# A change to a kernel

A Trainium2 kernel in Tile. Each change is traced through the code before it is run; then its result is given, and at the end why.

## The reference

~~~python
import jax, jax.numpy as jnp
from jax import lax
import numpy as np
D_MODEL = 1024
BATCH = 1
SEQ = 2048
DEPTH = 2
HEAD_DIM = 64
N_HEADS_A = D_MODEL // HEAD_DIM
WIDTH_A = N_HEADS_A * HEAD_DIM
N_Q_HEADS_B = D_MODEL // HEAD_DIM
N_KV_HEADS_B = 4
GROUP_B = N_Q_HEADS_B // N_KV_HEADS_B
WIDTH_B = N_Q_HEADS_B * HEAD_DIM
KV_WIDTH_B = N_KV_HEADS_B * HEAD_DIM
WINDOW = 128
Q_BLOCK = 128
ROT_DIM = HEAD_DIM // 4
ROPE_THETA = 500000.0
EPS = 1e-6
N_A_LAYERS = DEPTH // 2
N_B_LAYERS = DEPTH - N_A_LAYERS
kernel_name = "yoco_fox_swa_sink_hybrid"
def rmsnorm(x, g):
    xf = x.astype(jnp.float32)
    y = xf * lax.rsqrt(jnp.mean(xf * xf, axis=-1, keepdims=True) + EPS)
    return (y * g.astype(jnp.float32)).astype(x.dtype)
def partial_rope(x, positions):
    x_rot, x_pass = x[..., :ROT_DIM], x[..., ROT_DIM:]
    half = ROT_DIM // 2
    inv_freq = jnp.power(jnp.float32(ROPE_THETA), -jnp.arange(0, ROT_DIM, 2, dtype=jnp.float32) / ROT_DIM)
    ang = positions.astype(jnp.float32)[:, None] * inv_freq[None, :]
    cos = jnp.cos(ang)[None, :, None, :]
    sin = jnp.sin(ang)[None, :, None, :]
    xr = x_rot.astype(jnp.float32)
    x1, x2 = xr[..., :half], xr[..., half:]
    rot = jnp.concatenate([x1 * cos - x2 * sin, x1 * sin + x2 * cos], axis=-1)
    return jnp.concatenate([rot.astype(x.dtype), x_pass], axis=-1)
def fox_attention(q, k, v, log_f):
    b, s, h, d = q.shape
    nb = s // Q_BLOCK
    scale = HEAD_DIM ** -0.5
    c = jnp.cumsum(log_f, axis=1)
    c_k = jnp.transpose(c, (0, 2, 1))
    q_blocks = jnp.moveaxis(q.reshape(b, nb, Q_BLOCK, h, d), 1, 0)
    c_blocks = jnp.moveaxis(c_k.reshape(b, h, nb, Q_BLOCK), 2, 0)
    k_pos = jnp.arange(s)
    def block(args):
        idx, qi, ci = args
        logits = jnp.einsum('bqhd,bkhd->bhqk', qi, k, preferred_element_type=jnp.float32) * scale
        logits = logits + ci[..., :, None] - c_k[..., None, :]
        q_pos = idx * Q_BLOCK + jnp.arange(Q_BLOCK)
        causal = k_pos[None, :] <= q_pos[:, None]
        logits = jnp.where(causal, logits, -jnp.inf)
        p = jax.nn.softmax(logits, axis=-1)
        return jnp.einsum('bhqk,bkhd->bqhd', p.astype(v.dtype), v)
    out = lax.map(block, (jnp.arange(nb), q_blocks, c_blocks))
    return jnp.moveaxis(out, 0, 1).reshape(b, s, h, d)
def swa_sink_attention(q, k, v, sinks):
    b, s, hq, d = q.shape
    hkv = k.shape[2]
    g = hq // hkv
    nb = s // WINDOW
    scale = HEAD_DIM ** -0.5
    qb = q.reshape(b, nb, WINDOW, hkv, g, d)
    pad = ((0, 0), (WINDOW, 0), (0, 0), (0, 0))
    kb = jnp.pad(k, pad).reshape(b, nb + 1, WINDOW, hkv, d)
    vb = jnp.pad(v, pad).reshape(b, nb + 1, WINDOW, hkv, d)
    k_band = jnp.concatenate([kb[:, :-1], kb[:, 1:]], axis=2)
    v_band = jnp.concatenate([vb[:, :-1], vb[:, 1:]], axis=2)
    logits = jnp.einsum('bnqhgd,bnkhd->bnhgqk', qb, k_band, preferred_element_type=jnp.float32) * scale
    diff = (jnp.arange(WINDOW)[:, None] + WINDOW) - jnp.arange(2 * WINDOW)[None, :]
    in_window = (diff >= 0) & (diff < WINDOW)
    k_abs = jnp.arange(nb)[:, None] * WINDOW + jnp.arange(2 * WINDOW)[None, :] - WINDOW
    valid = in_window[None] & (k_abs >= 0)[:, None, :]
    logits = jnp.where(valid[None, :, None, None], logits, -jnp.inf)
    sink = jnp.broadcast_to(sinks.astype(jnp.float32).reshape(1, 1, hkv, g, 1, 1), logits.shape[:-1] + (1,))
    probs = jax.nn.softmax(jnp.concatenate([logits, sink], axis=-1), axis=-1)[..., :-1]
    out = jnp.einsum('bnhgqk,bnkhd->bnqhgd', probs.astype(v.dtype), v_band)
    return out.reshape(b, s, hq, d)
def setup_inputs(seed: int = 0) -> dict:
    key = jax.random.key(seed)
    ks = jax.random.split(key, 20)
    f32 = jnp.float32
    in_a = 3 * WIDTH_A + N_HEADS_A + WIDTH_A
    in_b = WIDTH_B + WIDTH_B
    return {
        "x": jax.random.normal(ks[0], (BATCH, SEQ, D_MODEL), f32),
        "positions": jnp.arange(SEQ, dtype=jnp.int32),
        "norm_a_g": 1.0 + 0.02 * jax.random.normal(ks[1], (N_A_LAYERS, D_MODEL), f32),
        "w_in_a": jax.random.normal(ks[2], (N_A_LAYERS, D_MODEL, in_a), f32) * D_MODEL ** -0.5,
        "b_forget": 3.0 + 0.1 * jax.random.normal(ks[3], (N_A_LAYERS, N_HEADS_A), f32),
        "qnorm_a_g": 1.0 + 0.02 * jax.random.normal(ks[4], (N_A_LAYERS, HEAD_DIM), f32),
        "knorm_a_g": 1.0 + 0.02 * jax.random.normal(ks[5], (N_A_LAYERS, HEAD_DIM), f32),
        "w_out_a": jax.random.normal(ks[6], (N_A_LAYERS, WIDTH_A, D_MODEL), f32) * WIDTH_A ** -0.5,
        "kv_norm_g": 1.0 + 0.02 * jax.random.normal(ks[7], (D_MODEL,), f32),
        "w_kv": jax.random.normal(ks[8], (D_MODEL, 2 * KV_WIDTH_B), f32) * D_MODEL ** -0.5,
        "knorm_b_g": 1.0 + 0.02 * jax.random.normal(ks[9], (HEAD_DIM,), f32),
        "norm_b_g": 1.0 + 0.02 * jax.random.normal(ks[10], (N_B_LAYERS, D_MODEL), f32),
        "w_in_b": jax.random.normal(ks[11], (N_B_LAYERS, D_MODEL, in_b), f32) * D_MODEL ** -0.5,
        "qnorm_b_g": 1.0 + 0.02 * jax.random.normal(ks[12], (N_B_LAYERS, HEAD_DIM), f32),
        "sinks": 0.5 * jax.random.normal(ks[13], (N_B_LAYERS, N_Q_HEADS_B), f32),
        "w_out_b": jax.random.normal(ks[14], (N_B_LAYERS, WIDTH_B, D_MODEL), f32) * WIDTH_B ** -0.5,
    }
def reference(x, positions, norm_a_g, w_in_a, b_forget, qnorm_a_g, knorm_a_g, w_out_a,
              kv_norm_g, w_kv, knorm_b_g, norm_b_g, w_in_b, qnorm_b_g, sinks, w_out_b):
    b, s, _ = x.shape
    h = x
    k_shared = None
    v_shared = None
    for layer in range(DEPTH):
        if layer < N_A_LAYERS:
            i = layer
            u = rmsnorm(h, norm_a_g[i])
            proj = u @ w_in_a[i]
            q, k, v, f_logit, gate = jnp.split(
                proj, [WIDTH_A, 2 * WIDTH_A, 3 * WIDTH_A, 3 * WIDTH_A + N_HEADS_A], axis=-1)
            q = rmsnorm(q.reshape(b, s, N_HEADS_A, HEAD_DIM), qnorm_a_g[i])
            k = rmsnorm(k.reshape(b, s, N_HEADS_A, HEAD_DIM), knorm_a_g[i])
            v = v.reshape(b, s, N_HEADS_A, HEAD_DIM)
            log_f = jax.nn.log_sigmoid((f_logit + b_forget[i]).astype(jnp.float32))
            o = fox_attention(q, k, v, log_f).reshape(b, s, WIDTH_A)
            h = h + (o * jax.nn.silu(gate)) @ w_out_a[i]
        else:
            if layer == N_A_LAYERS:
                u_kv = rmsnorm(h, kv_norm_g)
                k_s, v_s = jnp.split(u_kv @ w_kv, [KV_WIDTH_B], axis=-1)
                k_shared = partial_rope(rmsnorm(k_s.reshape(b, s, N_KV_HEADS_B, HEAD_DIM), knorm_b_g), positions)
                v_shared = v_s.reshape(b, s, N_KV_HEADS_B, HEAD_DIM)
            j = layer - N_A_LAYERS
            u = rmsnorm(h, norm_b_g[j])
            q, gate = jnp.split(u @ w_in_b[j], [WIDTH_B], axis=-1)
            q = partial_rope(rmsnorm(q.reshape(b, s, N_Q_HEADS_B, HEAD_DIM), qnorm_b_g[j]), positions)
            o = swa_sink_attention(q, k_shared, v_shared, sinks[j]).reshape(b, s, WIDTH_B)
            h = h + (o * jax.nn.silu(gate)) @ w_out_b[j]
    return h
_drawn_inputs = setup_inputs
def setup_inputs(seed=0):
    import zlib
    import numpy as np
    out = dict(_drawn_inputs(seed))
    spreads = {}
    factors = {'norm_a_g': 8.0,
     'b_forget': 4.541,
     'qnorm_a_g': 8.0,
     'knorm_a_g': 8.0,
     'kv_norm_g': 8.0,
     'knorm_b_g': 8.0,
     'norm_b_g': 8.0,
     'qnorm_b_g': 8.0,
     'sinks': 200.0}
    for name, (base, spread) in spreads.items():
        noise = np.random.default_rng([zlib.crc32(name.encode()), seed]).standard_normal(out[name].shape)
        drawn = base * np.exp(spread * noise) if base else spread * noise
        out[name] = __import__('jax').numpy.asarray(drawn.astype(out[name].dtype))
    for name, factor in factors.items():
        out[name] = (out[name] * factor).astype(out[name].dtype)
    return out
~~~

## The kernel

This version passes the check below. Parts that the changes do not touch are left out, as marked.

~~~python
import math
from contextlib import ExitStack
from functools import partial
from itertools import cycle
import numpy as np
import concourse.bass as bass
import concourse.tile as tile
from concourse import mybir
from concourse._compat import with_exitstack
F32 = mybir.dt.float32
F32R = mybir.dt.float32r
BF16 = mybir.dt.bfloat16
I16 = mybir.dt.int16
I32 = mybir.dt.int32
AF = mybir.ActivationFunctionType
ALU = mybir.AluOpType
AX = mybir.AxisListType
PSUM = bass.MemoryType.PSUM
DRAM = bass.MemoryType.DRAM
P = 128
S = 2048
D = 1024
NTB = S // P
NDT = D // P
H = 16
HD = 64
NKV = 4
G = H // NKV
CH = 512
NCH = S // CH
EPS = 1e-6
NEG = -1e30
ROT = 16
THETA = 500000.0
V_LAG = 3
AHEAD = 13
SUM_LAG = 5
LOAD_AT = 7
PREP_AT = (284, 298)
RAW_AT = 302
KEPT = 2 * 3 * NDT
PAIRS_LOADED = 5
PAIRS_READY = 2
KV_LOAD_AT = 1
KV_SPLIT_AT = 3
NORM_AHEAD = 2
LOADED_AHEAD = 3
QK_LAG = 1
FACTOR_AT = 7
ROW_AT = 2
JOBS_AT = (0, 3, 6, 9)
MAX_AT = 5
EARLY = 24
REST_AT = 3
VECTORS_AT = 8
ANGLES_AT = 11
FORGET_AT = (1, 5, 8, 9, 10, 11)
T_LAG_B = 3
V_LAG_B = 4
O_LAG_B = 8
B_AHEAD = 8
B_LOAD_AT = 6
B_SPLIT_AT = 4
FEED_1 = 0
FEED_2 = 6
SLOTS = dict(big=8, st=4, wr=2, wh=9, wl=9, sq=2, qn=2, rows=1, rot=1, ro1=1, ro2=2)
BANKS = dict(b2=3, pa=1, pb=1)
BANKS_B = dict(b2=2, fl=1, pa=2, pb=1)
BANKS_ATT = dict(sc=3, mx=1, pa=1, pb=1, ac=1)
def r_(ap):
    return ap.bitcast(F32R)
def f_(ap):
    return ap.bitcast(F32)
class Pairs:
    def __init__(self, trunk, w):
        self.t, self.w = trunk, w
        self.tiles, self.raws, self.W, self.Y = {}, {}, {}, {}
        self.loaded = self.ready = 0
    def load(self, s, tags=("wh", "wl", "wh", "wl")):
        self.tiles[s] = [self.t.sb(tag, [P, CH]) for tag in tags]
        self.t.gated_load(s // NDT, s % NDT, self.tiles[s])
        self.loaded = s + 1
    def prepare(self, s):
        if s % 4 == 0:
            self.Y[s // 4] = self.t.sb("big", [P, 4, 2, CH], F32R)
        self.t.gated(self.y(s), self.tiles.pop(s))
        self.ready = s + 1
    def y(self, s):
        return self.Y[s // 4][:, s % 4]
    def weight_load(self, p, to=None):
        self.raws[p] = self.t.sb("st", [P, D]) if to is None else to
        self.t.nc.sync.dma_start(out=self.raws[p], in_=self.w[p * P : (p + 1) * P, :])
    def weight_split(self, p):
        nc = self.t.nc
        if p % 2 == 0:
            both = self.t.sb("big", [P, 2, 2, D], F32R)
            self.W[p], self.W[p + 1] = both[:, 0], both[:, 1]
        h, lo = (self.W[p][:, k] for k in range(2))
        raw = self.raws.pop(p)
        nc.scalar.copy(h, raw)
        nc.vector.tensor_tensor(lo, raw, f_(h), ALU.subtract)
    def step(self, s):
        while self.loaded < min(s + PAIRS_LOADED + 1, NCH * NDT):
            self.load(self.loaded)
        if self.ready < min(s + PAIRS_READY + 1, NCH * NDT):
            self.prepare(self.ready)
        if s + PAIRS_READY < NDT:
            self.weight_split(s + PAIRS_READY)
        if s + NDT // 2 < NDT:
            self.weight_load(s + NDT // 2)
class Trunk:
    def __init__(self, ctx, tc, a, out):
        self.ctx, self.tc, self.nc, self.a, self.out = ctx, tc, tc.nc, a, out
        dr = ctx.enter_context(tc.tile_pool(name="dram", bufs=1, space=DRAM))
        self.d = {
            name: dr.tile(shape, F32, name=name, tag=name)
# ... lines 117 to 135 left out
        self.const = ctx.enter_context(tc.tile_pool(name="const", bufs=1))
        self.mem = ctx.enter_context(tc.tile_pool(name="mem", bufs=1))
# ... lines 138 to 140 left out
    def sb(self, tag, shape, dt=F32, bufs=None):
        return self.mem.tile(shape, dt, name=tag, tag=tag, bufs=bufs or SLOTS[tag])
    def psum(self, banks):
        if self.acc_open is not None:
            self.acc_open.__exit__(None, None, None)
            self.acc_open = None
        if banks is not None:
            self.banks = banks
            self.acc_open = self.tc.tile_pool(
                name="acc", bufs=1, space=PSUM, reuse_waits="tile"
            )
            self.acc = self.acc_open.__enter__()
    def ps(self, tag, shape):
        return self.acc.tile(shape, F32, name=tag, tag=tag, bufs=self.banks[tag])
    def constants(self):
        nc, cp, a = self.nc, self.const, self.a
        def select(view, src, pattern, base, cm, fill):
            nc.gpsimd.affine_select(
                out=view, in_=src, pattern=pattern, compare_op=ALU.is_ge,
                fill=fill, base=base, channel_multiplier=cm,
            )
        def tile_(name, shape, dt=F32):
            return cp.tile(shape, dt, name=name, tag=name)
        self.ones = tile_("ones", [P, P])
        nc.gpsimd.memset(self.ones, 1.0)
        self.tri = tile_("tri", [P, P])
        select(self.tri, self.ones, [[1, P]], 0, -1, 0.0)
        self.ident = tile_("ident", [P, P])
        select(self.ident, self.tri, [[-1, P]], 0, 1, 0.0)
        self.fold = tile_("fold", [P, 32])
        nc.vector.tensor_tensor(self.fold, self.ident[:, :32], self.ident[:, 32:64], ALU.add)
        for c in (64, 96):
            nc.vector.tensor_tensor(self.fold, self.fold, self.ident[:, c : c + 32], ALU.add)
        nc.vector.tensor_single_scalar(self.fold, self.fold, 2.0, ALU.mult)
        self.identb = tile_("identb", [P, P], BF16)
        nc.vector.tensor_copy(self.identb, self.ident)
        self.mask_s = tile_("mask_s", [P, 2, P], BF16)
        nc.gpsimd.memset(self.mask_s, 0.0)
        for i in range(2):
            select(self.mask_s[:, i], self.mask_s[:, i], [[1, P]], 0, -1, NEG)
        self.band = tile_("band", [P, 2, P], BF16)
        nc.gpsimd.memset(self.band[:, 0], 0.0)
        select(self.band[:, 0, :], self.band[:, 0, :], [[-1, P]], 0, 1, NEG)
        nc.vector.tensor_tensor(self.band[:, 1], self.tri, self.ident, ALU.subtract)
        self.loads = []
        warm = tile_("warm", [P, 1])
        nc.scalar.activation(warm, self.ones[:, :1], AF.Sqrt)
        def vector(name, n, views):
            t = tile_(name, [P, n])
            for rows, src in views:
                self.loads.append((t[rows], src))
            return t
        def column(name, src, n):
            return vector(name, n, [(slice(0, P), src.rearrange("(t p) -> p t", p=P))])
        def pair_column(name, src):
            col = src.rearrange("(p o) -> p o", o=1)
            return vector(name, 1, [(slice(0, HD), col), (slice(HD, P), col)])
        def row(name, src, n):
            return vector(name, n, [(slice(0, P), src.to_broadcast([P, n]))])
        self.g_a = column("g_a", a["norm_a_g"][0], NDT)
        self.bf = row("bf", a["b_forget"], H)
# ... lines 202 to 209 left out
    def load_vectors(self, loads):
        for t, src in loads:
            self.tc.keep_in_program_order(
                self.nc.sync.dma_start(out=t, in_=src, allow_slow_non_contiguous=True)
            )
    def vectors(self):
        nc = self.nc
        self.load_vectors(self.loads[1:])
        for t in (self.g_qb, self.g_kb):
            for s in range(2):
                nc.vector.memset(t[s * HD : s * HD + ROT, :], 1.0)
        nc.vector.tensor_single_scalar(self.g_qb, self.g_qb, HD**-0.5, ALU.mult)
    def angles(self):
        nc, a = self.nc, self.a
        sh = [P, NTB, 8]
        pi = self.sb("sq", [P, NTB], I32)
        self.tc.keep_in_program_order(
            nc.sync.dma_start(
# ... lines 228 to 230 left out
        )
        pf = self.sb("qn", [P, NTB])
        nc.vector.tensor_copy(pf, pi)
        inv = np.power(
# ... lines 235 to 240 left out
        nc.vector.tensor_scalar(
            k, ang, float(np.float32(1.0 / (2.0 * math.pi))), magic, ALU.mult, ALU.add
        )
        nc.vector.tensor_single_scalar(k, k, magic, ALU.subtract)
        c1 = 6.28125
        c2 = float(np.float32(round((2 * math.pi - c1) * 2.0**20) / 2.0**20))
        c3 = float(np.float32(2 * math.pi - c1 - c2))
        for c in (c1, c2, c3):
            nc.vector.scalar_tensor_tensor(ang, k, -c, ang, ALU.mult, ALU.add)
        cst = self.const.tile([P, 2, NTB, 8], F32, name="cossin", tag="cossin")
        cs, sn = cst[:, 0], cst[:, 1]
        lim = 3.1415925
        nc.vector.tensor_scalar(sn, ang, lim, -lim, ALU.min, ALU.max)
        nc.vector.tensor_single_scalar(cs, sn, -1.0, ALU.mult)
        nc.vector.tensor_tensor(cs, cs, sn, ALU.max)
        nc.vector.tensor_scalar(cs, cs, -1.0, float(np.float32(math.pi / 2)), ALU.mult, ALU.add)
        nc.scalar.activation(cst, cst, AF.Sin)
        self.cs, self.sn = cs, sn
    def rotary(self, g):
        nc = self.nc
        t = self.sb("rot", [P, 2, NTB, ROT])
        C, T = t[:, 0], t[:, 1]
        def gb(lo):
            return g[:, lo : lo + 8].unsqueeze(1).to_broadcast([P, NTB, 8])
        nc.vector.tensor_tensor(C[:, :, :8], self.cs, gb(0), ALU.mult)
        nc.vector.tensor_tensor(C[:, :, 8:], self.cs, gb(8), ALU.mult)
        nc.vector.scalar_tensor_tensor(T[:, :, :8], self.sn, -1.0, gb(8), ALU.mult, ALU.mult)
        nc.vector.tensor_tensor(T[:, :, 8:], self.sn, gb(0), ALU.mult)
        return C, T
    def flip(self, out, in_):
        return self.nc.tensor.transpose(out, in_, self.ident)
    def rstd(self, sm, n, count, ss=None, out=None):
        nc = self.nc
        ss_, v, r, t = (sm[:, i, :n] for i in range(4))
        ss = ss_ if ss is None else ss
        nc.vector.tensor_scalar(v, ss, 1.0 / count, EPS, ALU.mult, ALU.add)
        nc.scalar.activation(t, v, AF.Sqrt)
        nc.vector.reciprocal(r, t)
        nc.vector.tensor_tensor(t, r, r, ALU.mult)
        nc.vector.scalar_tensor_tensor(t, t, -0.5, v, ALU.mult, ALU.mult)
        out = r if out is None else out
        nc.vector.scalar_tensor_tensor(out, t, 1.5, r, ALU.add, ALU.mult)
        return out
    def load_block(self, src, tb):
        xt = self.sb("wr" if tb % 2 and tb < NTB - 4 else "st", [P, D])
        if len(src.shape) == 4:
            self.nc.sync.dma_start(out=xt.rearrange("p (c t) -> p c t", t=P), in_=src[tb])
        else:
            self.nc.sync.dma_start(out=xt, in_=src[tb * P : (tb + 1) * P, :])
        return xt
    def split_block(self, xt, turned, uh, ul):
        nc = self.nc
        if turned:
            u = xt.rearrange("p (c t) -> p c t", t=P)
        else:
            u = self.ps("b2", [P, NDT, P])
            for dt in range(NDT):
                self.flip(u[:, dt, :], xt[:, dt * P : (dt + 1) * P])
        nc.scalar.copy(uh, u)
        nc.vector.tensor_tensor(ul, u, f_(uh), ALU.subtract)
    def block_squares(self, xt):
        nc = self.nc
        nc.scalar.activation(xt, xt, AF.Square)
        sums = self.sb("ro2", [P, P])
        nc.vector.tensor_reduce(sums, xt.rearrange("p (c t) -> p t c", t=P), AX.X, ALU.add)
        return sums
    def block_sums(self, both, tb):
        nc = self.nc
        ps = self.ps("pa", [P, 2])
        for i, sums in enumerate(both):
            self.tc.keep_in_program_order(
                nc.tensor.matmul(
                    ps[:, i : i + 1], sums, self.ones[:, :1], start=True, stop=True
                )
            )
        return ps
    def rstd_row(self, r, i):
        nc = self.nc
        ps = self.ps("pa", [NTB, P])
        self.tc.keep_in_program_order(self.flip(ps, r))
        row = self.sb("ro1", [NTB, P])
        nc.vector.tensor_single_scalar(row, ps, 0.5 if i else 1.0, ALU.mult)
        nc.sync.dma_start(out=self.d["rr"][i].rearrange("(b t) -> b t", t=P), in_=row)
# ... lines 324 to 359 left out
    def weights_ahead(self, src, g, hs, ls):
        raws = {}
        for i in range(KV_SPLIT_AT - KV_LOAD_AT + NDT // 2):
# ... lines 363 to 376 left out
            yield
    def split_weight(self, h, lo, raw, gain):
        nc = self.nc
        return (
            nc.scalar.activation(h, raw, AF.Copy, scale=gain),
            nc.vector.scalar_tensor_tensor(lo, raw, gain, f_(h), ALU.mult, ALU.subtract),
        )
    def qk_norm(self, ps, nh, tb, rope, r0):
# ... lines 385 to 394 left out
        if rope is not None:
            C, T = rope
            t1, t2 = self.sb("ro1", [P, nh, ROT]), self.sb("ro2", [P, nh, ROT])
            def bc(tab, lo, n):
                return tab[:, tb, lo : lo + n].unsqueeze(1).to_broadcast([P, nh, n])
            nc.vector.tensor_tensor(t1, qn[:, :, :ROT], bc(C, 0, ROT), ALU.mult)
# ... lines 401 to 404 left out
    def qk_transpose(self, qn, nh, gain, stage, t0, tag):
        nc = self.nc
        np_ = nh // 2
        tps = self.ps(tag, [P, np_, P])
        qf = qn.rearrange("p h d -> p (h d)")
        for j in range(np_):
            self.flip(tps[:, j, :], qf[:, j * P : (j + 1) * P])
        hv, lv = (s[:, :, t0 : t0 + P] for s in stage)
        nc.scalar.activation(r_(hv), tps, AF.Copy, scale=gain)
        nc.vector.scalar_tensor_tensor(r_(lv), tps, gain, hv, ALU.mult, ALU.subtract)
    def qk_store(self, stage, dst, p0, np_, t0, w, hi_first):
        view = dst.rearrange("(p s) r t -> s r p t", s=2)
        for which, t in enumerate(stage):
            r0 = 0 if hi_first == (which == 0) else HD
            for s in range(2):
                self.nc.sync.dma_start(
                    out=view[s, r0 : r0 + HD, p0 : p0 + np_, t0 : t0 + w],
                    in_=t[s * HD : (s + 1) * HD],
                )
    def v_tile(self, ps, nh, dst, r0):
        nc = self.nc
        st = self.sb("sq" if nh <= 4 else "st", [P, nh, P])
        pv = ps.rearrange("p (h d) -> p h d", d=HD)
        nc.scalar.activation(r_(st[:, :, :HD]), pv, AF.Copy, scale=r0)
        nc.vector.scalar_tensor_tensor(
            r_(st[:, :, HD:]), pv, r0, st[:, :, :HD], ALU.mult, ALU.subtract
        )
        nc.sync.dma_start(out=dst, in_=st)
    def factor_rows(self, i, ch):
        rows = self.sb("rows", [P, CH])
        self.nc.sync.dma_start(
            out=rows,
            in_=self.d["rr"][i : i + 1, ch * CH : (ch + 1) * CH].to_broadcast([P, CH]),
        )
        return rows
    def to_row(self, m, row):
        nc = self.nc
        for j in range(4):
            nc.sync.dma_start(
                out=f_(row[:, j * P : (j + 1) * P]), in_=f_(m[:, j : j + 1]),
                allow_slow_non_contiguous=True,
            )
# ... lines 447 to 451 left out
        def parts(tb):
            ch, t0 = divmod(tb * P, CH)
            if ch not in uh:
                uh[ch] = self.sb("big", [P, NDT, CH], F32R)
                ul[ch] = self.sb("big", [P, NDT, CH], F32R)
            return (u[ch][:, :, t0 : t0 + P] for u in (uh, ul))
        def load(tb):
            blocks[tb] = xt = self.load_block(src, tb)
            if not turned:
                _, junk = parts(tb)
                if tb % 2 == 0:
                    small[tb] = self.sb("sm", [P, 4, 8], bufs=4)
                ss = small[tb // 2 * 2][:, 0, tb % 2 : tb % 2 + 1]
                nc.scalar.activation(
                    junk, xt.rearrange("p (c t) -> p c t", t=P), AF.Square, accum_out=ss
                )
        def fetch(n, loads=()):
            while done[0] < min(n, NTB):
                load(done[0])
                done[0] += 1
                for other in loads:
                    other()
                loads = ()
        def upto(n, loads=()):
            while done[1] < min(n, NTB):
                fetch(done[1] + LOADED_AHEAD, loads)
                loads = ()
                tb = done[1]
                self.split_block(blocks[tb], turned, *parts(tb))
                done[1] += 1
        def factor(tb, dt):
            both = (tb, tb + 1)
            if tb % 2:
                return
            if turned and dt == 0:
                for b in both:
                    blocks[b] = self.block_squares(blocks[b])
            if dt == FACTOR_AT:
                sm = self.sb("sm", [P, 4, 8], bufs=4) if turned else small[tb]
                ss = self.block_sums([blocks[b] for b in both], tb) if turned else None
                self.rstd(sm, 2, D, ss=ss, out=factors[:, tb : tb + 2])
        return upto, factor, uh, ul, factors, fetch
    def projections(self, normed, groups, row, later=None, pre=None, hook=None, first=None):
# ... lines 495 to 499 left out
            def load_raw(dt):
                g0 = groups[0]
                nc.sync.dma_start(
                    out=raw0[:, dt : dt + 2, :],
                    in_=g0["w"][dt * P : (dt + 2) * P, g0["c0"] : g0["c0"] + CH].rearrange(
                        "(k p) c -> p k c", p=P
                    ),
                )
# ... lines 508 to 514 left out
        SW = 2 * P
        stages = {}
        z, forget = None, []
        def finish(q, qn, tb):
            t0 = (tb * P) % SW
            np_ = q["nh"] // 2
            if t0 == 0:
                stages[0] = tuple(self.sb("st", [P, np_, SW]) for _ in range(2))
            self.qk_transpose(qn, q["nh"], q["gain"], stages[0], t0, ("pa", "pb")[tb % 2])
            if t0 + P == SW:
                self.qk_store(
                    stages[0], q["dst"], q["p0"], np_, tb * P - t0, SW, q["hi_first"]
                )
# ... lines 528 to 530 left out
            def spill_u(ch, k, c0):
                t = (uh, ul)[k]
                c = slice(c0, c0 + NDT // 2)
                tc.keep_in_program_order(
                    nc.sync.dma_start(
                        out=spill[ch, k, c].rearrange("c p t -> p c t"), in_=f_(t[ch][:, c])
                    )
                )
            def split_w(dt):
                g = gain[:, dt : dt + 1]
                raw, hi, lo = (self.sb("st", [P, D]) for _ in range(3))
                nc.sync.dma_start(out=raw, in_=wg[dt * P : (dt + 1) * P, cg : cg + D])
                nc.scalar.activation(r_(hi), raw, AF.Copy, scale=g)
                nc.vector.scalar_tensor_tensor(r_(lo), raw, g, hi, ALU.mult, ALU.subtract)
                for k, t in enumerate((hi, lo)):
                    nc.sync.dma_start(
                        out=wsplit[:, :, dt // 2, k, dt % 2, :].rearrange("f p x -> p f x"),
                        in_=t.rearrange("p (f x) -> p f x", x=P),
                    )
# ... lines 550 to 554 left out
        for gi, grp in enumerate(groups):
            x2 = grp.get("extra")
            n = grp["n"] + (x2[1] if x2 else 0)
            if gi or first is None:
                W = self.weights(
                    grp["w"], grp["c0"], grp["n"], grp["gain"], x2, ahead=None if gi else raw0
                )
            else:
                W = first
# ... lines 564 to 643 left out
    def forget(self, z):
# ... lines 645 to 649 left out
        def logs():
            self.log_sigmoid(z, e, u, d, r)
        def running():
# ... lines 653 to 663 left out
            nc.vector.tensor_tensor(z, inb, e, ALU.add)
        def rows(ch):
            sc = -float(HD) ** 0.5
            tr = self.ps(("pa", "pb")[ch % 2], [H, 4, P])
# ... lines 668 to 680 left out
    def log_sigmoid(self, z, e, u, d, r):
        nc = self.nc
        nc.vector.tensor_single_scalar(e, z, -1.0, ALU.mult)
        nc.vector.tensor_tensor(e, e, z, ALU.min)
        nc.scalar.activation(e, e, AF.Exp)
        nc.vector.tensor_single_scalar(u, e, 1.0, ALU.add)
        nc.vector.scalar_tensor_tensor(d, u, -1.0, e, ALU.add, ALU.subtract)
        nc.vector.reciprocal(r, u)
        nc.vector.tensor_tensor(d, d, r, ALU.mult)
        nc.scalar.activation(u, u, AF.Ln)
        nc.vector.tensor_tensor(u, u, d, ALU.subtract)
        nc.vector.scalar_tensor_tensor(r, z, 0.0, u, ALU.min, ALU.subtract)
    def attention_a(self, op):
# ... lines 694 to 704 left out
        NSB = CH // 32
# ... lines 706 to 711 left out
        def load_max(h):
            kb, qb = kbt[:67, h % 2, :], qbt[:67, h % 2, :]
            heads[h] = [None, kb, None, qb, None, None]
            nc.sync.dma_start(out=f_(kb[:HD, :]), in_=d["ka"][h, HD:, :])
            nc.sync.dma_start(out=f_(kb[64:66, :]), in_=d["ca"][:, h, :])
            nc.sync.dma_start(out=f_(qb[:HD, :]), in_=d["qa"][h, :HD, :])
        def load_rest(h):
            kq = self.sb("big", [P, 2, S], F32R)
            nc.sync.dma_start(out=f_(kq[:, 0, :]), in_=d["ka"][h])
            nc.sync.dma_start(out=f_(kq[:, 1, :]), in_=d["qa"][h])
            if h % 2 == 0:
                v2 = self.sb("big", [P, 2, NTB, P], F32R)
            else:
                v2 = heads[h - 1][5]
            v = v2[:, h % 2]
            nc.sync.dma_start(out=f_(v), in_=d["va"][h].rearrange("(n p) e -> p n e", p=P))
            heads[h][0], heads[h][2] = kq[:, 0, :], kq[:, 1, :]
            heads[h][4:] = v, v2
        def sums(u):
            h, ch = units[u]
            nc.vector.tensor_reduce(
                part[:, h % 2, ch, :], state[u][0].rearrange("p (b i) -> p b i", i=32),
                AX.X, ALU.add, apply_transpose=True,
            )
# ... lines 736 to 787 left out
        def blocks(ch, p):
            if p < 2 * ch:
                return [(2 * p, 0, 512, 0), (2 * p + 1, 0, 512, 512)]
            if p == 2 * ch:
                return [(2 * p, 0, 512, 0), (2 * p + 1, 128, 384, 512)]
            return [(2 * p, 256, 256, 0), (2 * p + 1, 384, 128, 256)]
# ... lines 794 to 895 left out
        def more_pieces(n):
            nonlocal loaded
            while len(pieces) < n and loaded < H:
                load_max(loaded)
                if loaded:
                    load_rest(loaded)
                for ch in range(NCH):
                    pieces.extend(max_pieces(loaded, ch))
                loaded += 1
# ... lines 905 to 910 left out
        def ahead(target):
            nonlocal done
            while done < min(target, len(pieces)):
                pieces[done]()
                done += 1
# ... lines 916 to 922 left out
        filler, fed, total = gate(), 0, NCH * NDT * NDT * 3
        gate_bank, weight_slots, rest = "pb", cycle(["wr"]), False
        def feed(n, pause=False):
            nonlocal fed, rest
            if pause and rest:
                rest = False
                return
            while fed < min(total, n):
                next(filler, None)
                fed += 1
                if pause and fed % (3 * NDT) == 0:
                    rest = True
                    break
        pending, due = [], []
        for n, (u, p) in enumerate(steps):
            h, ch = units[u]
            if n % per_head == LOAD_AT and h + 1 < H:
# ... lines 940 to 951 left out
            while due and due[0][0] <= n:
                recips(*due.pop(0)[1])
            feed((total - KEPT) * (n + 1) // len(steps), pause=True)
            if n == RAW_AT:
                raw = self.sb("big", [P, NDT // 2, D])
                for p in range(NDT // 2):
                    op.weight_load(p, raw[:, p])
            if n in PREP_AT:
                op.load(PREP_AT.index(n), ("qn", "wh", "qn", "wl"))
# ... lines 961 to 963 left out
        for item in pending:
            values(item)
            feed(fed + NDT)
        gate_bank = "pb"
        for _, args in due:
            recips(*args)
        for p in range(PAIRS_READY):
            op.weight_split(p)
        for _ in filler:
            pass
    def gated_load(self, ch, p, tiles):
        nc, d = self.nc, self.d
        rows, cols = slice(p * P, (p + 1) * P), slice(ch * CH, (ch + 1) * CH)
        m, c, g, rb = tiles
        nc.sync.dma_start(out=m, in_=d["om"][rows, cols])
        nc.sync.dma_start(out=c, in_=d["oc"][rows, cols])
        nc.sync.dma_start(out=g, in_=d["gt"][rows, cols])
        for s in range(2):
            h = 2 * p + s
# ... lines 983 to 986 left out
    def gated(self, y, tiles):
        nc = self.nc
        m, c, g, rb = tiles
        yh, yl = (y[:, k] for k in range(2))
        nc.gpsimd.tensor_tensor(m, m, c, ALU.add)
        nc.vector.tensor_tensor(m, m, rb, ALU.mult)
        nc.vector.tensor_tensor(m, m, g, ALU.mult)
        nc.scalar.copy(yh, m)
        nc.vector.tensor_tensor(yl, m, f_(yh), ALU.subtract)
    def out_a(self, op, res, dst, ahead, fetch, norm):
        nc = self.nc
        xr = None
        for s in range(NCH * NDT):
            ch, p = divmod(s, NDT)
            last = p == NDT - 1
            if p == 0:
                acc = [self.ps("b2", [P, 2, CH]) for _ in range(3)]
                bank = [[a[:, n] for n in range(2)] for a in acc]
                bank.append([self.ps(t, [P, CH]) for t in ("pa", "pb")])
                xr = self.sb("big", [P, CH // P, D])
            if 1 <= p <= CH // P:
                t0 = ch * CH + (p - 1) * P
                nc.sync.dma_start(out=xr[:, p - 1], in_=res[t0 : t0 + P, :])
            if s == NDT:
                self.gk16 = self.sb("part", [P, ROT], bufs=1)
# ... lines 1012 to 1018 left out
            for tb in range(CH // P):
                for nh in range(2):
                    for i, (k, j) in enumerate(((0, 0), (0, 1), (1, 0))):
                        nc.tensor.matmul(
                            bank[tb][nh], op.y(s)[:, k, tb * P : (tb + 1) * P],
                            op.W[p][:, j, nh * CH : (nh + 1) * CH],
                            start=(p == 0 and i == 0), stop=(last and i == 2),
                        )
                    if last and tb == CH // P - 1:
                        x_ = xr[:, tb, nh * CH : (nh + 1) * CH]
                        nc.vector.tensor_tensor(x_, bank[tb][nh], x_, ALU.add)
                if last:
                    if tb < CH // P - 1:
                        x_ = xr[:, tb].rearrange("p (n c) -> p n c", n=2)
                        nc.vector.tensor_tensor(x_, acc[tb], x_, ALU.add)
                    t0 = ch * CH + tb * P
                    nc.sync.dma_start(out=dst[t0 : t0 + P, :], in_=xr[:, tb])
                    if ch == NCH - 1 and tb == CH // P - 2:
                        norm(1)
    def attention_b(self, w_out, res, dst):
        nc, d = self.nc, self.d
        units = [(i, g) for i in range(NTB) for g in range(NKV)]
        N = len(units)
        blk, st, dvs, operands = {}, {}, {}, {}
        def load(i):
            k0 = max(i - 1, 0) * P
            w = (i + 1) * P - k0
            ts_ = slice(i * P, (i + 1) * P)
            if i < 2:
                operands[i] = self.sb("big", [P, 4 * 1024], F32R)
            t = operands[i % 2]
            qa = t[:, : H * P].rearrange("p (h q) -> p h q", q=P)
            ka = t[:, H * P : H * P + NKV * 256].rearrange("p (g k) -> p g k", k=256)
            k2 = t[:, H * P + NKV * 256 :].rearrange("p (g k) -> p g k", k=256)
            kd = d["kb"][:, :, k0 : k0 + w]
            nc.sync.dma_start(out=f_(qa), in_=d["qb"][:, :, ts_].rearrange("h r t -> r h t"))
            nc.sync.dma_start(out=f_(ka[:, :, :w]), in_=kd.rearrange("g r t -> r g t"))
            if i < 2:
                nc.gpsimd.memset(f_(k2[:HD]), 0.0)
            nc.sync.dma_start(
                out=f_(k2[HD:, :, :w]), in_=kd[:, :HD, :].rearrange("g r t -> r g t")
            )
            blk[i] = [ka, k2, qa, None, None, w]
        def load_v(i):
            ts_ = slice(i * P, (i + 1) * P)
            v = self.sb(("qn", "qn", "rows")[i % 3], [P, NKV, P], F32R)
            nc.sync.dma_start(
                out=f_(v), in_=d["vb"][:, ts_, :].rearrange("g t e -> t g e")
            )
            g = yg[:, 2 + i % 2, :].rearrange("p (c t) -> p c t", t=P)
            nc.sync.dma_start(out=g, in_=d["gtb"][:, ts_].rearrange("(c p) t -> p c t", p=P))
            blk[i][3:5] = v, g
        def scores(u):
# ... lines 1072 to 1074 left out
            for h in range(G):
                for j, k in enumerate((ka, k2)):
                    nc.tensor.matmul(
                        ps[:, h, 2 * P - w :], qa[:, g * G + h, :], k[:, g, :w],
                        start=j == 0, stop=j == 1,
                    )
            lg = ps[:, :, P:]
            if i == 0:
                m = self.band[:, 0].unsqueeze(1).to_broadcast([P, G, P])
                nc.vector.tensor_tensor(lg, lg, m, ALU.add)
            else:
                m = self.band[:, 1].bitcast(I16).unsqueeze(1).to_broadcast([P, G, P])
# ... lines 1087 to 1098 left out
        def norm_weights(u):
            pf, rs = st[u]
            self.tc.keep_in_program_order(nc.vector.reciprocal(rs, rs))
            nc.gpsimd.tensor_tensor(
                pf, pf, rs.unsqueeze(2).to_broadcast([P, G, P]), ALU.mult
            )
            st[u] = pf
        def weights_t(u):
# ... lines 1107 to 1113 left out
            nc.scalar.copy(ph, ps)
            nc.vector.tensor_tensor(pl, ps, f_(ph), ALU.subtract)
            if i:
                tri = self.tri.unsqueeze(1).to_broadcast([P, 2 * G, P])
                nc.gpsimd.tensor_tensor(
                    own.rearrange("p k h q -> p (k h) q"),
                    f_(both).rearrange("p k h q -> p (k h) q"), tri, ALU.mult,
                )
            st[u] = (ph, pl, own[:, 0], own[:, 1])
        def differences(i):
            v, before = f_(blk[i][3]), f_(blk[i - 1][3])
            t = self.sb("wl", [P, NKV, P])
            nc.gpsimd.tensor_tensor(t, v, before, ALU.subtract)
            t_ = t[:, :, :HD]
            nc.gpsimd.tensor_tensor(t_, t_, t[:, :, HD:], ALU.add)
            dv = self.sb("wh", [P, NKV, P], F32R)
            nc.scalar.copy(dv[:, :, :HD], t_)
            nc.gpsimd.tensor_tensor(dv[:, :, HD:], t_, f_(dv[:, :, :HD]), ALU.subtract)
            dvs[i] = dv
        def values(u):
# ... lines 1134 to 1140 left out
                terms = ((v, ph), (v, pl))
            pv = self.ps("pa", [P, G, P])
            for n_, (v, src) in enumerate(terms):
                nc.tensor.matmul(
                    pv.rearrange("p h q -> p (h q)"), v[:, g, :],
                    src.rearrange("p h q -> p (h q)"),
                    start=n_ == 0, stop=n_ == len(terms) - 1,
                )
            cr = self.sb("wr", [HD, G, P])
            nc.scalar.copy(cr, pv[HD:])
            y = pv[:, 1::2, :]
            for s in (1, 0):
                nc.vector.tensor_tensor(
                    y[s * HD : (s + 1) * HD], pv[:HD, s::2, :], cr[:, s::2, :], ALU.add
                )
            pr = slice(g * G // 2, (g + 1) * G // 2)
            nc.vector.tensor_tensor(y, y, blk[i][4][:, pr, :], ALU.mult)
            yh, yl = (yt(i, k, pr) for k in range(2))
            nc.scalar.copy(yh, y)
            nc.vector.tensor_tensor(yl, y, f_(yh), ALU.subtract)
        yg = self.sb("big", [P, 4, 1024])
        yv = yg[:, :2, :].rearrange("p k (c t) -> p k c t", t=P)
        odd, php = [], None
        def yt(i, k, pr):
            if i % 2 == 0:
                return r_(yv[:, k, pr, :])
            t = odd[k][pr.start // 4]
            return t[:, pr.start % 4 : pr.start % 4 + pr.stop - pr.start, :]
        W, raws = [[None] * 2 for _ in range(2)], {}
        def weight_load(j):
            half, t = 1 - j // 4, j % 4 * 2
            raws[j] = self.sb("wr", [P, 2, CH])
            nc.sync.dma_start(
                out=raws[j],
                in_=w_out[t * P : (t + 2) * P, half * CH : (half + 1) * CH].rearrange(
                    "(k p) c -> p k c", p=P
                ),
            )
        def weight_split(j):
            half, t = 1 - j // 4, j % 4 * 2
            if t % 4 == 0:
                W[half][t // 4] = self.sb("big", [P, 2, 4, CH], F32R)
            h, lo = (W[half][t // 4][:, k, t % 4 : t % 4 + 2, :] for k in range(2))
            raw = raws.pop(j)
            nc.scalar.copy(h, raw)
            nc.vector.tensor_tensor(lo, raw, f_(h), ALU.subtract)
        load(0)
        load_v(0)
        yield
        self.psum(BANKS_B)
        def project():
            for i in range(NTB):
                rows = slice(i * P, (i + 1) * P)
                for nh in range(2) if i else (1, 0):
                    ns = slice(nh * CH, (nh + 1) * CH)
                    xr = self.sb("sq", [P, CH])
                    nc.sync.dma_start(out=xr, in_=res[rows, ns])
                    ps = self.ps("fl" if (i, nh) == (NTB - 1, 0) else "pb", [P, CH])
                    for p in range(NDT):
                        for n_, (y, k) in enumerate(((0, 0), (0, 1), (1, 0))):
                            nc.tensor.matmul(
                                ps, yt(i, y, slice(p, p + 1))[:, 0, :],
                                W[nh][p // 4][:, k, p % 4, :],
                                start=(p == 0 and n_ == 0), stop=(p == NDT - 1 and n_ == 2),
                            )
                            if n_ == 2 and p == NDT - 1:
                                nc.vector.tensor_tensor(xr, ps, xr, ALU.add)
                                nc.sync.dma_start(out=dst[rows, ns], in_=xr)
                            yield
        filler, fed, total = project(), 0, NTB * 2 * NDT * 3
        def feed(n):
            nonlocal fed
            while fed < min(n, total):
                next(filler, None)
                fed += 1
        per = total // N
        for n in range(N + V_LAG_B):
            if n < N:
                scores(n)
            if 0 < n <= N:
                norm_weights(n - 1)
            if n == T_LAG_B:
                php = self.sb("big", [P, 2, 2, 2, G, P], F32R)
            if n == V_LAG_B + NKV:
                odd += [[self.sb(t, [P, 4, P], F32R) for _ in range(2)] for t in ("wh", "wl")]
            if 0 <= n - B_SPLIT_AT < NDT:
                weight_split(n - B_SPLIT_AT)
            if 0 <= n + 1 - B_SPLIT_AT < NDT:
                weight_load(n + 1 - B_SPLIT_AT)
            o = (n - O_LAG_B) * per
            feed(o + FEED_1)
            if n % NKV == 1 and NKV < n < N:
                differences(n // NKV)
            if 0 <= n - T_LAG_B < N:
                weights_t(n - T_LAG_B)
            feed(o + FEED_2)
            if 0 <= n - V_LAG_B < N:
                values(n - V_LAG_B)
            feed(o + per)
            if n < N:
                i, g = units[n]
                if g == NKV - 2 and i + 1 < NTB:
                    load(i + 1)
                if g == NKV - 1 and i + 1 < NTB:
                    load_v(i + 1)
            yield
        feed(total)
    def layer_a(self):
        a, d = self.a, self.d
        x, w = a["x"][0], a["w_in_a"][0]
        def group(c0, heads, extra=None, **parts):
            return dict(w=w, c0=c0, n=heads * HD, gain=self.g_a, extra=extra, **parts)
        def q_(h0, nh, c0=0):
            return dict(nh=nh, gain=self.g_qa, dst=d["qa"], p0=h0 // 2, hi_first=True, c0=c0)
        def k_(h0, nh):
            return dict(nh=nh, gain=self.g_ka, dst=d["ka"], p0=h0 // 2, hi_first=False, c0=0)
        def v_(h0, nh):
            return dict(c0=0, nh=nh, h0=h0, dst=d["va"])
        groups = [
            group(2 * D, 8, v=v_(0, 8)),
# ... lines 1261 to 1269 left out
        def hook(tb, dt):
            if (tb, dt) == (MAX_AT, 0) or tb >= MAX_AT + 3 and dt in (1, 4, 6):
                next(steps)
# ... lines 1273 to 1286 left out
    def layer_b(self, normed, first):
        a, d = self.a, self.d
        w = a["w_in_b"][0]
        groups = [
            dict(
                w=a["w_kv"], c0=0, n=CH, gain=self.g_kv,
                qk=dict(
                    nh=NKV, gain=self.g_kb, dst=d["kb"], p0=0, c0=0, hi_first=True,
                    rope=self.gk16,
                ),
                v=dict(c0=NKV * HD, nh=NKV, h0=0, dst=d["vb"]),
            )
        ]
        for hf in range(2):
            groups.append(
                dict(
                    w=w, c0=hf * CH, n=CH, gain=self.g_b,
                    qk=dict(
                        nh=8, gain=self.g_qb, dst=d["qb"], p0=hf * 4, c0=0, hi_first=False,
                        rope=self.gq16,
                    ),
# ... lines 1308 to 1314 left out
        def hook(n):
            if n == B_LOAD_AT or n >= NTB - B_AHEAD:
                next(steps)
        self.projections(normed, groups, 1, hook=hook, first=first)
# ... lines 1319 to 1321 left out
def yoco_kernel(ctx: ExitStack, tc: tile.TileContext, a: dict, out: bass.AP):
    t = Trunk(ctx, tc, a, out)
    t.constants()
    t.layer_b(*t.layer_a())
_INS = [
# ... lines 1327 to 1329 left out
def kernel(**inputs):
# ... lines 1331 to 1333 left out
    arrays, a = {}, {}
    x = np.asarray(inputs["x"]).reshape(NTB, P, NDT, P)
    inputs["x_t"] = x.transpose(0, 3, 2, 1)
    for name in _INS + ["x_t"]:
        v = np.ascontiguousarray(inputs[name])
        arrays[f"in_{name}"] = v
        a[name] = nc.dram_tensor(
            f"in_{name}", v.shape, mybir.dt.from_np(v.dtype), kind="ExternalInput"
        ).ap()
    out = nc.dram_tensor("out_h", (1, S, D), F32, kind="ExternalOutput").ap()
# ... lines 1344 to 1348 left out
~~~

## The check

Each version is built for the chip and then run in the instruction-level simulator with its race detector on. The run must end, and the outputs must be finite and agree with the reference within bounds. A version can fail by a data race, a semaphore race, a deadlock, NaN or inf, wrong values, a read of memory that it has not written, or a refusal by the build. The simulator fills memory that was never written with NaN and refuses most reads of bytes that still belong to an earlier tile. Tile gives a tile its slot at its first write; tiles of one tag take their slots in the order in which the code first writes them, while other ready work may be reordered; a deadlock over slots is found when the kernel is built.

## Change 1, to the kernel above

~~~diff
--- before.py
+++ after.py
@@ -61,6 +61,7 @@
 B_AHEAD = 8
 B_LOAD_AT = 6
 B_SPLIT_AT = 4
+LOW_BY_GPSIMD = (5, 7)
 FEED_1 = 0
 FEED_2 = 6
 SLOTS = dict(big=8, st=4, wr=2, wh=9, wl=9, sq=2, qn=2, rows=1, rot=1, ro1=1, ro2=2)
@@ -1183,7 +1184,8 @@
             h, lo = (W[half][t // 4][:, k, t % 4 : t % 4 + 2, :] for k in range(2))
             raw = raws.pop(j)
             nc.scalar.copy(h, raw)
-            nc.vector.tensor_tensor(lo, raw, f_(h), ALU.subtract)
+            engine = nc.gpsimd if j in LOW_BY_GPSIMD else nc.vector
+            engine.tensor_tensor(lo, raw, f_(h), ALU.subtract)
         load(0)
         load_v(0)
         yield
@@ -1196,17 +1198,22 @@
                     xr = self.sb("sq", [P, CH])
                     nc.sync.dma_start(out=xr, in_=res[rows, ns])
                     ps = self.ps("fl" if (i, nh) == (NTB - 1, 0) else "pb", [P, CH])
-                    for p in range(NDT):
-                        for n_, (y, k) in enumerate(((0, 0), (0, 1), (1, 0))):
-                            nc.tensor.matmul(
-                                ps, yt(i, y, slice(p, p + 1))[:, 0, :],
-                                W[nh][p // 4][:, k, p % 4, :],
-                                start=(p == 0 and n_ == 0), stop=(p == NDT - 1 and n_ == 2),
-                            )
-                            if n_ == 2 and p == NDT - 1:
-                                nc.vector.tensor_tensor(xr, ps, xr, ALU.add)
-                                nc.sync.dma_start(out=dst[rows, ns], in_=xr)
-                            yield
+                    cw = CH // 2 if (i, nh) == (NTB - 1, 1) else CH
+                    for c in range(0, CH, cw):
+                        cs = slice(c, c + cw)
+                        for p in range(NDT):
+                            for n_, (y, k) in enumerate(((0, 0), (0, 1), (1, 0))):
+                                nc.tensor.matmul(
+                                    ps[:, cs], yt(i, y, slice(p, p + 1))[:, 0, :],
+                                    W[nh][p // 4][:, k, p % 4, cs],
+                                    start=(p == 0 and n_ == 0), stop=(p == NDT - 1 and n_ == 2),
+                                )
+                                if n_ == 2 and p == NDT - 1:
+                                    nc.vector.tensor_tensor(xr[:, cs], ps[:, cs], xr[:, cs], ALU.add)
+                                    nc.sync.dma_start(
+                                        out=dst[rows, ns][:, cs], in_=xr[:, cs]
+                                    )
+                                yield
         filler, fed, total = project(), 0, NTB * 2 * NDT * 3
         def feed(n):
             nonlocal fed
~~~

### Trace

**Step 1. The hunks.**
- Hunk 1 adds the constant `LOW_BY_GPSIMD = (5, 7)`. No buffer is touched.
- Hunk 2, in `weight_split(j)` of `attention_b`, moves the subtraction that writes `lo` to GpSimd for j = 5 and 7. It touches the "wr" tile `raw` and the "big" tile `W[half][t // 4]`.
- Hunk 3, in `project()`, adds a loop over column pieces `c`. `cw` is 256 for (i, nh) = (15, 1) and 512 otherwise. It touches the PSUM tile "pb" or "fl", the "sq" tile `xr`, the `dst` columns, and the number of `yield`s.

**Step 2. Are the GpSimd operands legal?** `engine.tensor_tensor(lo, raw, f_(h), ALU.subtract)` reads `raw` ("wr", SBUF, [128, 2, 512] F32) and `f_(h)`, and writes `lo`, an F32R slice of a "big" SBUF tile. None of these is in PSUM, which is the memory the Trainium skill's PSUM page bars GpSimd from. The shapes agree: `W` is [P, 2, 4, CH] and the slice `[:, k, t % 4 : t % 4 + 2, :]` is [128, 2, 512]. An F32R output of a GpSimd subtraction already occurs in `differences`: `nc.gpsimd.tensor_tensor(dv[:, :, HD:], t_, f_(dv[:, :, :HD]), ALU.subtract)`, with the same operand types. The arithmetic is also the same: an fp32 difference rounded into F32R. Nothing is refused here.

**Step 3. Who writes `raw` and `h` before GpSimd reads them?** For j = 5: `half = 1 - 1 = 0`, `t = 1 * 2 = 2`, `t % 4 = 2`, so the code uses `W[0][0]`, which j = 4 (t = 0) allocated. For j = 7: `t = 6`, and `W[0][1]` comes from j = 6 (t = 4, `t % 4 == 0`). `raws.pop(j)` has been set by `weight_load(j)` one turn earlier, and `nc.scalar.copy(h, raw)` stands just before the subtraction. All are pool tiles, so Tile derives the waits from the accesses. This closes with the line `nc.scalar.copy(h, raw)`.

**Step 4. Can the move make a cycle over "wr" (2 slots)?** Turn n splits j = n - 4, then loads j = n - 3, and later writes `cr` in `values(n - 4)`.
- At n = 8: split 4, load raw 5, `cr` of unit 4.
- At n = 9: split 5, load raw 6, `cr` of unit 5.

Raw 6 may take the slot of raw 5, which is released once the scalar copy and the GpSimd subtraction of split 5 have read it. On GpSimd, the multiplication of `norm_weights(8)` stands before it; its input comes from `scores(8)`, which is written earlier in the code and needs nothing from raw 6. `differences(2)` and the `tri` product of `weights_t(6)` come after it. At n = 11, the subtraction of split 7 follows `norm_weights(10)`, and no raw tile waits behind it. Every edge goes backwards in code order, so no cycle appears.

**Step 5. Does one accumulation disturb the other in the split bank?** For (15, 1) the tile is `ps` = "pb", since "fl" is only for (15, 0). It is [128, 512] F32 = 2 KiB, one bank. Piece c = 0 fills columns 0:256 with 24 matmuls, `start` at (p, n_) = (0, 0), `stop` at (7, 2). If piece c = 256 then began with `start`, it would clear the bank's bits but not the data, by the Trainium skill's PSUM page, and the first group has by then had its last matmul. The vector read of columns 0:256 and the next matmuls share the bank; Tile serialises two engines in one bank of a tile. The numbers of the first piece are safe.

**Step 6. Do the slices fit?** `W[nh][p // 4][:, k, p % 4, cs]` is [128, 256], `ps[:, cs]` is [128, 256], and `dst[rows, ns][:, cs]` is [128, 256] with columns 512:768 for c = 0 and 768:1024 for c = 256. For the first trip (0, 1) and a middle one such as (7, 0), `cw = 512`, `range(0, 512, 512)` gives only c = 0, and all is as before. The slices are consistent.

**Step 7. How many times is the generator advanced?** `yield` stands inside the `n_` loop, so each piece gives 8 * 3 = 24 yields.
- Before: 16 * 2 * 24 = 768 yields.
- After: 31 * 24 + 2 * 24 = 792 yields.

The driver line is unchanged: `filler, fed, total = project(), 0, NTB * 2 * NDT * 3`, so `total` = 768. `feed` runs `while fed < min(n, total)`, one `next(filler, None)` each, so at most 768 advances occur. Is there any other drain of this `filler`? It is local to `attention_b`; the printed end is `feed(total)`, with no `for _ in filler`.

**Step 8. Where does the 768th advance stop?** `per` = 768 // 64 = 12. The last loop turn is n = 67, with `o` = 59 * 12 = 708, so `feed(o + per)` reaches 720. At 720 the blocks up to (14, 1) are done (30 * 24). `feed(total)` gives 48 more: 24 for (15, 0), 24 for (15, 1) with c = 0. The 768th advance runs matmul (7, 2) of c = 0, the addition on `xr[:, 0:256]` and its store, then pauses at `yield`. Piece c = 256 is never resumed: its 24 matmuls, its addition and its store are never issued.

**Step 9. What is left in the result?** `dst[1920:2048, 768:1024]` is written by no instruction: each other (i, nh) writes other rows or the other 512 columns. Which tensor `layer_b` passes as `dst` stands in a left-out part. `attention_b` adds the last residual, and `out` is declared `(1, S, D)` as `ExternalOutput`, so `dst` is by the reference's structure the output. Its 128 by 256 block then holds never-written memory, which the simulator fills with NaN. No instruction in the printed code reads that block on the chip, so it surfaces as non-finite output rather than as a refused read.

**Step 10. Weighing.** The GpSimd subtraction is legal and ordered, and the bank split is sound in itself. The count mismatch, 792 yields against 768 advances, is certain on every schedule: the last quarter of the columns of the last 128 rows is never produced. The forecast is that the build succeeds and the run ends, but the output contains NaN in that block. Finite wrong values would follow only if the output buffer began with something other than the fill.

Verdict before the run: it produces NaN or inf (chance of passing: 3 in 100).

### Result

The version produced NaN or inf.

~~~text
output 0 (1, 2048, 1024): relative error nan (under 2e-2 is asked for); farthest at (0, 1920, 768): nan for 30.55786895751953; 32768 of 2097152 elements are not finite
~~~

## Why change 1 failed

Another version passed the same check. Against the failing version:

~~~diff
--- before.py
+++ after.py
@@ -1214,7 +1214,7 @@
                                         out=dst[rows, ns][:, cs], in_=xr[:, cs]
                                     )
                                 yield
-        filler, fed, total = project(), 0, NTB * 2 * NDT * 3
+        filler, fed, total = project(), 0, (NTB * 2 + 1) * NDT * 3
         def feed(n):
             nonlocal fed
             while fed < min(n, total):
~~~

`project()` yields after every matmul. The block `(i, nh) == (NTB - 1, 1)` now has `cw = CH // 2`, so it runs two passes of 8 * 3 = 24 yields: 31 * 24 + 2 * 24 = 792 in all. The driver still stops at `total` = `NTB * 2 * NDT * 3` = 768, because `feed` loops `while fed < min(n, total)` and the last call is `feed(total)`.

The 768th advance performs the addition and store of columns 0:256 of that block and pauses. The pass c = 256 never issues, so rows 1920:2048, columns 768:1024 get no store. That is 128 * 256 = 32768 elements, with first index (0, 1920, 768), which are the message's figures. The simulator's NaN fill of never-written memory turns the omission into NaN.

The repair line `(NTB * 2 + 1) * NDT * 3` gives 33 * 24 = 792, so the generator runs its last pass. `per` stays 792 // 64 = 12, so the earlier pacing is unchanged. It cures the fault rather than silencing the check.

The deciding rule comes from the code: a generator's remaining work is lost when its driver counts too few steps. In the passing kernel `total` equalled the 768 yields. A chip would be harmed too (not run): the missing instructions are absent from the program, and the block would hold whatever the output buffer had before.

The trace in hindsight. Steps 7 and 8 decided it: 792 yields against 768 advances, with 720 reached by the last loop turn and the remaining 48 covering (15, 0) and the first half of (15, 1). Step 9 placed the gap at `dst[1920:2048, 768:1024]`, which the message's position and count confirm. That step took `dst` to be the output from the reference's structure, because the call lies in left-out lines; the result settles that. The other version passes with only `total` changed, so the GpSimd subtraction of steps 2 to 4 and the split bank of steps 5 and 6 also stand in a version that passed.

To carry over. When a change adds passes to a generator that is advanced by a fixed count, recount its yields against the driver's total, and check whether anything drains it after the last feed.
